# A change to a kernel

A Trainium2 kernel in raw Bass. Each change is traced through the code before it is run; then its result is given, and at the end why.

## The inputs

From the reference program:

~~~python
D_MODEL = 1024
BATCH = 1
SEQ = 512
DEPTH = 2
N_META = 16
BLOCK = 128
N_FRONT = BLOCK - N_META
ROPE_THETA = 500000.0
ROT_FRAC_DIV = 4
EPS = 1e-6
NEG_INF = -1e30
D_FF = 2816
DIFF_HEADS = 4
DIFF_HEAD_DIM = 64
DIFF_V_DIM = 2 * DIFF_HEAD_DIM
DIFF_EPS = 1e-5
MLA_HEADS = 4
MLA_NOPE = 128
MLA_ROPE = 64
MLA_V = 128
MLA_Q_RANK = 256
MLA_KV_RANK = 256
SWA_HEADS = 16
SWA_KV_HEADS = 2
SWA_GROUP = SWA_HEADS // SWA_KV_HEADS
SWA_HEAD_DIM = 64
WINDOW = 128
N_EVEN = (DEPTH + 1) // 2
N_ODD = DEPTH // 2
DIFF_QK_COLS = DIFF_HEADS * 2 * DIFF_HEAD_DIM
DIFF_V_COLS = DIFF_HEADS * DIFF_V_DIM
AB_SPLITS = (DIFF_QK_COLS,
             2 * DIFF_QK_COLS,
             2 * DIFF_QK_COLS + DIFF_V_COLS,
             2 * DIFF_QK_COLS + DIFF_V_COLS + MLA_Q_RANK,
             2 * DIFF_QK_COLS + DIFF_V_COLS + MLA_Q_RANK + MLA_KV_RANK)
AB_IN_COLS = AB_SPLITS[-1] + MLA_ROPE
AB_OUT_COLS = DIFF_V_COLS + MLA_HEADS * MLA_V
SWA_Q_COLS = SWA_HEADS * SWA_HEAD_DIM
~~~

The reference program's inputs, by name, type and shape:

~~~text
x: float32 [1, 512, 1024]
meta_tokens: float32 [16, 1024]
ffn1_norm: float32 [2, 1024]
ffn1_w_gate: float32 [2, 1024, 2816]
ffn1_w_up: float32 [2, 1024, 2816]
ffn1_w_down: float32 [2, 2816, 1024]
mix_norm: float32 [2, 1024]
ab_w_in: float32 [1, 1024, 2112]
diff_lambda_q1: float32 [1, 64]
diff_lambda_k1: float32 [1, 64]
diff_lambda_q2: float32 [1, 64]
diff_lambda_k2: float32 [1, 64]
diff_subln: float32 [1, 128]
mla_q_norm: float32 [1, 256]
mla_w_uq: float32 [1, 256, 768]
mla_kv_norm: float32 [1, 256]
mla_w_ukv: float32 [1, 256, 1024]
ab_w_out: float32 [1, 1024, 1024]
swa_w_qkv: float32 [1, 1024, 1280]
swa_b_qkv: float32 [1, 1280]
swa_sinks: float32 [1, 16]
swa_w_out: float32 [1, 1024, 1024]
swa_b_out: float32 [1, 1024]
ffn2_norm: float32 [2, 1024]
ffn2_w_gate: float32 [2, 1024, 2816]
ffn2_w_up: float32 [2, 1024, 2816]
ffn2_w_down: float32 [2, 2816, 1024]
final_norm: float32 [1024]
~~~

## The kernel

This version passes the check below. Parts that the changes do not touch are left out, as marked.

~~~python
from contextlib import ExitStack
import numpy as np
import concourse.bass as bass
from concourse import mybir
F32 = mybir.dt.float32
F32R = mybir.dt.float32r
BF16 = mybir.dt.bfloat16
ACT = mybir.ActivationFunctionType
ALU = mybir.AluOpType
AX = mybir.AxisListType
P = 128
D = 1024
KD = D // P
META = 16
SEQ = 512
T = META + SEQ
HALF_T = T // 2
F = 2816
FH = F // P // 2
EPS = 1e-6
DIFF_EPS = 1e-5
LAMBDA_INIT = 0.8 - 0.6 * 1.0
DH, DV = 4, 128
MH = 4
MLA_ITEMS = 5 * MH
SH, SD = 16, 64
# ... lines 27 to 32 stand in the diff
NORMS = 7
C_QN, C_KVN, C_SUBLN = NORMS * KD, NORMS * KD + 2, NORMS * KD + 4
C_BQKV = C_SUBLN + 1
C_BOUT = C_BQKV + 10
N_PARAMS = C_BOUT + KD
N_ROW = 4 * 64 + SH
class Span:
    def __init__(self, first):
# ... lines 41 to 44 left out
        else:
            self.width, self.chunks = SEQ, [(0, first)]
            self.stat_starts = [first + P * s for s in range(SEQ // P)]
    def ps(self, pair):
        return pair[:, 0:len(self.chunks), 0:self.width]
    def sb(self, row):
        return row[:, self.first:T].rearrange("p (c n) -> p c n", c=len(self.chunks))
    def ps_at(self, pair, token, n):
        bank = (token - self.first) // self.width
        col = (token - self.first) % self.width
        return pair[:, bank, col:col + n]
ALL = Span(0)
OUT = Span(META)
class Tile:
    def __init__(self, kind, dst, index=0, k=KD, src="x", bias=None):
        self.kind, self.dst, self.index = kind, dst, index
        self.k, self.src, self.bias = k, src, bias
        self.jobs = []
        self.beats = None
        self.aux_ahead = False
    def slot(self):
        return self.o % 2 if self.beats is None or self.aux_ahead else 0
class Item:
    def __init__(self, kind, i, hd, g, p):
        self.kind, self.i, self.hd, self.g, self.p = kind, i, hd, g, p
        self.scale = (192 if kind == "mla" else 64) ** -0.5
# ... lines 71 to 75 left out
            self.blocks = [(0, j, TILE_START[j], j) for j in range(i + 1)]
            per = 4
        self.turns = [self.blocks[j:j + per] for j in range(0, len(self.blocks), per)]
        self.width = META + P * i if i else P
        self.chunks = ([(0, 0, self.width)] if self.width <= 512 else
                       [(c, c * HALF_T, HALF_T) for c in range(2)])
# ... lines 82 to 91 stand in the diff
    for n, unit in enumerate(units[9:]):
# ... lines 93 to 99 stand in the diff
    units += [[Tile("rope_p", "sq", i, bias=2 + i)] for i in range(8)]
    for n, unit in enumerate(units[2:]):
        unit[0].beats = [(), (False, False)] if n == 0 else [(4, 6) if n == 1 else (2, 5), (True, True)]
    units[2][0].aux_ahead = True
    return units
def attention_items(which):
    items = []
    if which == "ab":
        for kind, g0 in (("mla", 0), ("diff", 5)):
# ... lines 109 to 113 left out
def beats_of(items):
    beats = [{} for _ in range(len(items) + 6)]
    for it in items:
# ... lines 117 to 121 left out
        if it.last:
# ... lines 123 to 134 left out
def plan():
# ... lines 136 to 138 left out
    def units(kind, ks, tiles_each, **more):
        st = dict(kind=kind, u0=len(unit_k), o0=at["o"], **more)
# ... lines 141 to 146 left out
    def stats(span, sq):
# ... lines 148 to 151 left out
    def splits_h(st):
        at["norm"] += 1
        st.update(last=True, norm=at["norm"], sq0=at["sq"])
        at["sq"] += KD
    def ffn(n, span):
        at["gated"] = 2 * FH * (n + 1)
        for half in range(2):
            first = half == 0
            units("gu", [KD] * 2 * FH, [1] * 2 * FH, w0=(2 * n + half) * 2 * FH, f0=(2 * n + half) * FH,
                  norm=at["norm"], span=span, stats=stats(span, at["sq"]) if first else None)
            st = units("dn", [FH] * KD, [1] * KD, k=FH, span=span, scale=0.5, weights="dn",
                       w0=(2 * n + half) * KD, act_lo=(2 * n + half + 1) * FH, last=False)
        splits_h(st)
    def projections(which, its_units):
        st = units("proj", [sum(t.k for t in ts) for ts in its_units], [len(ts) for ts in its_units],
                   which=which, units=its_units,
                   pool_from=5 if which == "ab" else 2, norm=at["norm"], act_lo=at["gated"], stats=stats(ALL, at["sq"]))
# ... lines 169 to 220 left out
                it.after = tiles["mv", 3], tiles["mqr", 1], tiles["mv", 3]
# ... lines 222 to 227 left out
        st.update(flat=flat, items=items, beats=beats_of(items), groups=att["g"])
    def out_projection(weights, span, bias):
        st = units("dn", [KD] * KD, [1] * KD, k=KD, span=span, scale=1.0, bias=bias,
                   weights=weights, w0=0, act_lo=None, o_lo=att["g"])
# ... lines 232 to 235 left out
        dn.update(early={c: [k for a, b in blocks for k in a], 1 - c: [k for a, b in blocks for k in b]},
                  early_o_lo=proj["groups"] - (5 if proj["which"] == "ab" else 1))
# ... lines 238 to 253 left out
    stages.append(dict(kind="final", stats=stats(OUT, at["sq"])))
    return stages, unit_k, unit_last
def build(nc, x_t, w_gu, w_dn, w_ab, w_uq, w_ukv, w_abo, w_swa, w_swo, params, row, consts,
# ... lines 257 to 261 left out
    with ctx:
# ... lines 263 to 269 left out
        ROW = T * 4
# ... lines 271 to 284 left out
        rbc = place("rbc", [P, T], F32)
        con = place("con", [P, 3 * P + 2], F32)
        mask_bf = place("mask_bf", [P, 3 * P], BF16)
        par = place("par", [P, N_PARAMS], F32)
# ... lines 289 to 321 left out
        final = place("final", [P, KD, T], F32, at_att + 4 * ROW)
        att = [place(f"att{i}", [P, T], F32, at_att + i * ROW) for i in range(19)]
        mqn, mqr, mkn = att[9:13], att[13:15], att[15:19]
# ... lines 325 to 329 left out
        mv = place("mv", [P, 5, 512], F32, at_att + 19 * ROW + 10240)
# ... lines 331 to 337 left out
        dest = {"dq": dq, "dk": dk, "kr": kr, "mqn": mqn, "mqr": mqr, "mkn": mkn, "dv": dv,
                "mv": mv, "sq": sq, "sk": sk, "sv": sv}
# ... lines 340 to 344 left out
        rbcs = {"x": rbc, "cq": rbc_q, "ckv": rbc_kv}
        dest["craw"] = [craw[:, i, :] for i in range(4)]
# ... lines 347 to 352 left out
        tiles_ps = [ctx.enter_context(nc.psum_tensor(f"tile{i}", [P, 2, 512], F32)) for i in range(2)]
        aux_ps = [ctx.enter_context(nc.psum_tensor(f"aux{i}", [P, 2, 512], F32)) for i in range(2)]
        scores_ps = [tiles_ps[1], aux_ps[0]]
        turn_ps, value_ps = aux_ps[1][:, 0, :], aux_ps[1][:, 1, :]
# ... lines 357 to 359 left out
        def sem(name):
            return ctx.enter_context(nc.semaphore(name))
# ... lines 362 to 367 left out
        tile_out = sem("tile_out")
        aux_full = sem("aux_full")
        aux_out = sem("aux_out")
# ... lines 371 to 396 left out
        sink_exp = sem("sink_exp")
        o_squared = sem("o_squared")
        o_mean = sem("o_mean")
        o_rstd_ready = sem("o_rstd_ready")
        o_taken = sem("o_taken")
        o_ready = sem("o_ready")
# ... lines 403 to 409 stand in the diff
        def landed_count(u):
            return 16 * (u // 2 + 1)
        block = ctx.enter_context(nc.Block())
        @block.sync
        def _(sp):
            sp.dma_start(raw[:, 0, 0:KD * P], w_gu[0, :, :]).then_inc(landed[0], 16)
            sp.dma_start(par[:, :], params).then_inc(params_in, 16)
            for part in range(4):
                ks = slice(part * KD // 4, (part + 1) * KD // 4)
                sp.dma_start(h[:, ks, :], x_t[:, ks, :]).then_inc(h_in[part], 16)
            sp.dma_start(raw[:, 1, 0:KD * P], w_gu[1, :, :]).then_inc(landed[1], 16)
            sp.dma_start(con[:, :], consts).then_inc(consts_in, 16)
            sp.dma_start(mask_bf[:, :], masks).then_inc(consts_in, 16)
            sp.dma_start(lambdas[:, :], row[0:256].partition_broadcast(P)).then_inc(consts_in, 16)
            sp.dma_start(sinks[:, :], row[256:N_ROW].partition_broadcast(P)).then_inc(consts_in, 16)
            sp.dma_start(tab[:, :, :], tables).then_inc(tables_in, 16)
            sources = {"dn": w_dn, "abo": w_abo, "swo": w_swo}
            def load_pairs(src, w0, u0, k, first, last):
                with sp.Fori(first, last) as i:
                    for c in range(2):
                        sp.wait_ge(lo_ready, i * 2 + (u0 + c - 1))
                        sp.dma_start(raw[:, (u0 + c) % 2, 0:k * P],
                                     src[bass.ds(i * 2 + (w0 + c), 1), :, :].rearrange("a p n -> (a p) n")
                                     ).then_inc(landed[(u0 + c) % 2], 16)
            def swap(t):
                sp.wait_ge(tile_out, t.o + 1)
                if t.rope > 1:
                    sp.wait_ge(rope_done, t.rope - 1)
                for start in (0, 64):
                    for to, frm in ((0, 8), (8, 0)):
                        sp.dma_start(swapped[start + to:start + to + 8, :], pre[start + frm:start + frm + 8, :]
                                     ).then_inc(swap_in, 16)
            for st in stages:
                if st["kind"] == "gu":
                    load_pairs(w_gu, st["w0"], st["u0"], KD, 0 if st["u0"] else 1, FH)
                elif st["kind"] == "dn":
                    load_pairs(sources[st["weights"]], st["w0"], st["u0"], st["k"],
                               0 if st["act_lo"] else 2, KD // 2)
                elif st["kind"] == "proj":
# ... lines 449 to 456 left out
                    for n, its_tiles in enumerate(st["units"] + [None]):
                        while loaded < min(n + 4, len(loads)):
                            u = u0 + loaded
                            sp.wait_ge(lo_ready, u - 1)
                            sp.dma_start(raw[:, u % 2, 0:unit_k[u] * P], loads[loaded]).then_inc(landed[u % 2], 16)
                            loaded += 1
# ... lines 463 to 470 stand in the diff
        def _(pe):
            def product(pair, span, blk, slot, x_hi, x_lo, start, stop):
                wh = w_hi[:, slot, blk * P:(blk + 1) * P]
                wl = w_lo[:, slot, blk * P:(blk + 1) * P]
                for n, (w, x) in enumerate(((wh, x_hi), (wh, x_lo), (wl, x_hi))):
                    for bank, t0 in span.chunks:
# ... lines 477 to 479 left out
            def stats_columns(a, span, sq_done):
                pe.wait_ge(summed, sq_done)
                if a >= 2:
                    pe.wait_ge(aux_out, a - 1)
                for j, t0 in enumerate(span.stat_starts):
                    mm = pe.matmul(aux_ps[a % 2][:, 0, j:j + 1], square_sum[:, t0:t0 + P], one_col,
                                   start=True, stop=True)
                mm.then_inc(aux_full, 1)
            def stats_spread(a, span, r):
                pe.wait_ge(rstd_ready, r + 1)
                if a >= 2:
                    pe.wait_ge(aux_out, a - 1)
                for j, t0 in enumerate(span.stat_starts):
                    mm = pe.matmul(span.ps_at(aux_ps[a % 2], t0, P),
                                   rstd[:, j:j + 1].to_broadcast([P, P]), ident, start=True, stop=True)
                mm.then_inc(aux_full, 1)
            def gate_up(st):
                u0, o0, span, norm, s = st["u0"], st["o0"], st["span"], st["norm"], st["stats"]
                first = 0
                if s:
                    for c in range(2):
                        pe.wait_ge(lo_ready, u0 + c + 1)
                        if o0 + c >= 2:
                            pe.wait_ge(tile_out, o0 + c - 1)
                        for k in range(KD):
                            if c == 0:
                                pe.wait_ge(xg_lo_ready, KD * norm + k + 1)
                            mm = product(tiles_ps[(o0 + c) % 2], span, k, (u0 + c) % 2,
# ... lines 508 to 516 left out
                with pe.Fori(first, FH) as f:
                    for c in range(2):
                        pe.wait_ge(lo_ready, f * 2 + (u0 + c + 1))
                        pe.wait_ge(tile_out, f * 2 + (o0 + c - 1))
                        for k in range(KD):
                            mm = product(tiles_ps[(o0 + c) % 2], span, k, (u0 + c) % 2,
                                         xg_hi[:, k, :], xg_lo[:, k, :], k == 0, k == KD - 1)
                        mm.then_inc(tile_full, 1)
            def down(st):
                u0, o0, span, nk = st["u0"], st["o0"], st["span"], st["k"]
                if st["act_lo"]:
                    pe.wait_ge(act_lo_ready, st["act_lo"] - 1)
                else:
                    pe.wait_ge(o_lo, st["o_lo"])
                    for c in range(2):
                        rest = [k for k in range(nk) if k not in st["early"][c]]
                        for k in rest:
                            mm = product(tiles_ps[(o0 + c) % 2], span, k, (u0 + c) % 2,
                                         act_hi[:, k, :], act_lo[:, k, :], False, k == rest[-1])
                        mm.then_inc(tile_full, 1)
                with pe.Fori(0 if st["act_lo"] else 1, KD // 2) as i:
                    for c in range(2):
                        pe.wait_ge(lo_ready, i * 2 + (u0 + c + 1))
                        pe.wait_ge(tile_out, i * 2 + (o0 + c - 1))
# ... lines 541 to 546 left out
            def early_blocks(proj, blocks):
                st = proj["out"]
                for c, k in blocks:
                    if k == st["early"][c][0]:
                        pe.wait_ge(lo_ready, st["u0"] + c + 1)
                        pe.wait_ge(o_lo, st["early_o_lo"])
                        if (st["o0"] + c) % 2 == 0:
                            pe.wait_ge(tile_out, st["o0"])
                            if proj["flat"][-1].jobs:
                                pe.wait_ge(aux_out, proj["flat"][-1].jobs[-1][1] + 1)
                        else:
                            pe.wait_ge(exp_done, proj["last_set"] + 1)
                    product(tiles_ps[(st["o0"] + c) % 2], st["span"], k, (st["u0"] + c) % 2,
                            act_hi[:, k, :], act_lo[:, k, :], k == st["early"][c][0], False)
            def auxiliary(jobs, pair=None):
                for what, a, of in jobs:
                    if what == "columns":
                        stats_columns(a, ALL, of)
                    elif what == "spread":
                        stats_spread(a, ALL, of)
                    else:
                        if of.bias is None:
                            pe.wait_ge(tile_out, of.o + 1)
                        else:
                            pe.wait_ge(biased, of.biased)
                        pe.wait_ge(aux_out, a - 1)
                        to = pair or aux_ps[a % 2]
                        if what == "rotate":
                            rot = rot_m if of.kind == "rope_m" else rot_p
                            for bank, t0 in ALL.chunks:
                                mm = pe.matmul(to[:, bank, 0:HALF_T], rot, pre[:, t0:t0 + HALF_T],
                                               start=True, stop=True)
                        else:
                            for j in range(1, 5):
                                pe.transpose(to[:, 0, (j - 1) * P:j * P],
                                             pre[:, TILE_START[j]:TILE_START[j] + P], ident)
                            mm = pe.transpose(to[:, 1, 0:P], pre[:, 0:P], ident)
                        mm.then_inc(aux_full, 1)
            def scores(it):
                q0 = TILE_START[it.i]
                if it.after:
                    plain, rope, value = it.after
                    if plain:
                        pe.wait_ge(tile_out, plain.o + 1)
                        pe.wait_ge(aux_out, plain.jobs[0][1] + 1)
                    pe.wait_ge(rope_done, rope.rope)
                    pe.wait_ge(aux_out, value.jobs[0][1] + 1)
                    if it.kind == "swa":
                        pe.wait_ge(windows_ready, 1)
                for c, (x, pair, before) in enumerate(it.sets):
# ... lines 597 to 607 left out
                    else:
                        for bank, k0, kn in it.chunks:
                            diagonal = k0 + kn == it.width
                            cols = slot[:, bank, 0:kn]
# ... lines 612 to 624 left out
            def turn_probabilities(it, part):
# ... lines 626 to 632 left out
                for place_in_bank, (kv, _, col, _) in enumerate(it.turns[part]):
                    if it.kind == "swa":
                        src = e_win[:, it.m % 2, kv, col:col + P]
                    elif it.kind == "diff":
                        src = mix[:, it.m % 2, col:col + P]
                    else:
                        src = e_buf[it.m % 2][:, col:col + P]
# ... lines 640 to 685 left out
            def projections(st):
                s, beats = st["stats"], iter(st["beats"])
                n = 0
                for at, its_tiles in enumerate(st["units"]):
# ... lines 690 to 692 left out
                    for t in its_tiles:
                        before = st["flat"][n - 1] if n else None
                        pe.wait_ge(tile_out, t.o if before and before.slot() == t.slot() else t.o - 1)
                        if before and before.beats is not None and before.jobs and not before.aux_ahead:
                            pe.wait_ge(aux_out, before.jobs[-1][1] + 1)
# ... lines 698 to 722 left out
                        if t.beats:
                            if t.beats[1][0]:
                                beat(next(beats))
                            if not t.aux_ahead:
                                auxiliary(t.jobs, tiles_ps[0])
# ... lines 728 to 734 left out
            for st in stages:
                if st["kind"] == "gu":
                    gate_up(st)
                elif st["kind"] == "dn":
                    down(st)
                elif st["kind"] == "proj":
                    projections(st)
                else:
                    s = st["stats"]
                    stats_columns(s["a"], OUT, s["sq"])
                    stats_spread(s["a"] + 1, OUT, s["r"])
        @block.scalar
        def _(act):
            def split_hi(u, k, i=0):
# ... lines 749 to 751 left out
                act.activation(w_hi[:, u % 2, 0:k * P], raw[:, u % 2, 0:k * P], ACT.Copy
                               ).then_inc(hi_ready, 1)
            def residual_hi(norm, d, span):
                row = h[:, bass.ds(d, 1), span.first:T].rearrange("p a n -> p (a n)")
                act.activation(xg_hi[:, bass.ds(d, 1), span.first:T].rearrange("p a n -> p (a n)"), row,
                               ACT.Copy, scale=par[:, bass.ds(d + norm * KD, 1)]).then_inc(xg_hi_ready, 1)
# ... lines 758 to 766 left out
            def gate_up(st):
                u0, o0, f0 = st["u0"], st["o0"], st["f0"]
                span = st["span"]
                def feature(f, i, ks):
                    split_hi(u0 + 2, ks[0], i)
                    act.wait_ge(tile_out, i * 2 + (o0 + 1))
# ... lines 773 to 776 left out
                    act.nop()
                    act.activation(act_hi[:, bass.ds(f, 1), span.first:T].rearrange("p a n -> p (a n)"),
                                   p_buf[:, span.first:T], ACT.Copy).then_inc(act_hi_ready, 1)
# ... lines 780 to 782 left out
            def down(st):
                u0, o0, span = st["u0"], st["o0"], st["span"]
                def pair(i, ks):
                    for c in range(2):
                        if ks:
                            split_hi(u0 + c + 2, ks[c], i)
                        if st["last"] and st["norm"] < NORMS - 1:
# ... lines 790 to 795 stand in the diff
            def exponentials(it):
                for c, (x, pair, _) in enumerate(it.sets):
                    slot = scores_ps[pair]
                    act.wait_ge(max_ready, x + 1)
                    if it.kind == "diff":
                        if it.before[2].kind == "diff":
                            act.wait_ge(mix_ready, it.before[2].mix)
                    elif it.before[2]:
                        act.wait_ge(pt_full, it.before[2].t_end)
                    if it.kind == "swa":
                        lo = 0 if it.i > 1 else P
                        for kv in range(2):
                            k = 2 * it.p + kv
                            ex = act.activation(e_win[:, it.m % 2, kv, lo:2 * P + META],
                                                slot[:, kv, lo:2 * P + META], ACT.Exp,
                                                bias=neg_max[:, it.g % 2, k:k + 1], scale=it.scale,
                                                accum_out=row_sum[:, it.g % 2, k:k + 1])
                    else:
                        k = 2 * it.p + c
                        e = (e_diff[it.m % 2][c] if it.kind == "diff" else e_buf[it.m % 2])[:, :]
                        if len(it.chunks) == 1:
                            dst, src = e[:, 0:it.width], slot[:, 0, 0:it.width]
                        else:
                            dst = e[:, 0:it.width].rearrange("p (c n) -> p c n", c=2)
                            src = slot[:, :, 0:HALF_T]
                        ex = act.activation(dst, src, ACT.Exp, bias=neg_max[:, it.g % 2, k:k + 1],
                                            scale=it.scale, accum_out=row_sum[:, it.g % 2, k:k + 1])
                    ex.then_inc(exp_done, 1)
# ... lines 824 to 829 stand in the diff
                keys = sk[0]
                for kv in range(2):
                    half = slice(64 * kv, 64 * (kv + 1))
                    act.activation(sk_win[half, kv, :, 2 * P:2 * P + META],
                                   keys[half, 0:META].unsqueeze(1).to_broadcast([64, 4, META]), ACT.Copy)
                    for i in range(1, 5):
                        lo = 0 if i > 1 else P
                        k0 = TILE_START[i] - P + lo
                        cp = act.activation(sk_win[half, kv, i - 1, lo:2 * P],
                                            keys[half, k0:k0 + 2 * P - lo], ACT.Copy)
                cp.then_inc(windows_ready, 1)
            def copy_probabilities(it, part):
                pt = (pt_swa if it.kind == "swa" else pt_ab)[:, it.m % 2, :]
                if part == 0 and it.before[2]:
                    act.wait_ge(pv_done, it.before[2].n + 1)
                act.wait_ge(pt_full, it.t0 + part + 1)
                pos, nb = it.turns[part][0][1], len(it.turns[part])
                act.activation(pt[:, pos * P:(pos + nb) * P], turn_ps[:, 0:nb * P], ACT.Copy
                               ).then_inc(pt_out, 1)
            def output_squares(it):
# ... lines 850 to 856 left out
                act.activation(o_mse[:, :], o_ms[:, :], ACT.Copy, scale=1.0 / DV, bias=DIFF_EPS
                               ).then_inc(o_mean, 1)
            def output_hi(it):
                act.wait_ge(o_turned, it.g + 1)
                src = output_ps(it)
                if it.i == 0:
                    k0 = 0 if it.kind == "diff" else 4
                    dst = act_hi[:, k0:k0 + 4, 0:META]
                    src = src.rearrange("p (f q) -> p f q", q=P)[:, :, 0:META]
                else:
                    dst = act_hi[:, it.hd + (4 if it.kind == "mla" else 0), META:T]
                if it.kind == "diff":
                    act.activation(dst, src, ACT.Copy, scale=gain_sub[:, 0:1]).then_inc(o_hi, 1)
                else:
                    act.activation(dst, src, ACT.Copy).then_inc(o_hi, 1)
# ... lines 872 to 885 left out
            def projections(st):
                beats = iter(st["beats"])
                for at, its_tiles in enumerate(st["units"]):
                    u = st["u0"] + at
                    for _ in (its_tiles[0].beats or [()])[0]:
                        beat(next(beats))
# ... lines 892 to 897 stand in the diff
                    for t in its_tiles:
                        if t.kind == "low_rank":
                            act.wait_ge(tile_out, t.o + 1)
                            col = (C_QN, C_QN + 1, C_KVN, C_KVN + 1)[t.index]
                            act.activation(act_hi[:, t.index, :], craw[:, t.index, :], ACT.Copy,
                                           scale=par[:, col:col + 1]).then_inc(low_hi_ready, 1)
                            act.wait_ge(summed, t.sq - 1)
                            act.activation(square[:, :], craw[:, t.index, :], ACT.Square
# ... lines 906 to 908 left out
                for steps in beats:
                    beat(steps)
            for st in stages:
                if st["kind"] == "gu":
                    gate_up(st)
                elif st["kind"] == "dn":
# ... lines 915 to 920 stand in the diff
            def step(ins):
                steps[0] += 1
                ins.then_inc(vec_step, 1)
                dve.wait_ge(vec_step, steps[0])
            def split_lo(u, k, i=0):
                dve.wait_ge(hi_ready, i * 2 + (u + 1))
                dve.tensor_tensor(w_lo[:, u % 2, 0:k * P], raw[:, u % 2, 0:k * P],
                                  w_hi[:, u % 2, 0:k * P], ALU.subtract).then_inc(lo_ready, 1)
            def residual_lo(norm, d, span):
                dve.wait_ge(xg_hi_ready, d + (norm * KD + 1))
                cols = slice(span.first, T)
                dve.scalar_tensor_tensor(
                    out=xg_lo[:, bass.ds(d, 1), cols].rearrange("p a n -> p (a n)"),
                    in0=h[:, bass.ds(d, 1), cols].rearrange("p a n -> p (a n)"),
                    scalar=par[:, bass.ds(d + norm * KD, 1)],
                    in1=xg_hi[:, bass.ds(d, 1), cols].rearrange("p a n -> p (a n)"),
                    op0=ALU.mult, op1=ALU.subtract).then_inc(xg_lo_ready, 1)
            def residual_square(sq0, d, span):
                row = h[:, bass.ds(d, 1), span.first:T].rearrange("p a n -> p (a n)")
                dve.wait_ge(summed, d + sq0)
                dve.tensor_tensor(square[:, span.first:T], row, row, ALU.mult).then_inc(squared, 1)
            def stats_mean(a, span, n_features):
                dve.wait_ge(aux_full, a + 1)
                n = len(span.stat_starts)
                dve.tensor_scalar(mean_sq[:, 0:n], aux_ps[a % 2][:, 0, 0:n], 1.0 / n_features, EPS,
                                  ALU.mult, ALU.add).then_inc(aux_out, 1)
            def stats_take(a, span, dst):
                dve.wait_ge(aux_full, a + 1)
                dve.tensor_copy(span.sb(dst[:, :]), span.ps(aux_ps[a % 2])).then_inc(aux_out, 1)
                dve.wait_ge(aux_out, a + 1)
# ... lines 951 to 964 left out
            for n in range(2):
                step(dve.tensor_tensor(lam_prod[:, :], lambdas[:, 128 * n:128 * n + 64],
                                       lambdas[:, 128 * n + 64:128 * n + 128], ALU.mult))
# ... lines 968 to 974 left out
            step(dve.tensor_scalar(gain_sub[:, :], par[:, C_SUBLN:C_SUBLN + 1], 1.0 - LAMBDA_INIT, None,
                                   ALU.mult))
            step(dve.memset(swapped[:, :], 0.0))
            step(dve.tensor_scalar(neg_sink[:, :], sinks[:, :], -1.0, None, ALU.mult))
            def gate_up(st):
                u0, o0, f0, span, s = st["u0"], st["o0"], st["f0"], st["span"], st["stats"]
                cols = slice(span.first, T)
# ... lines 982 to 984 left out
                def feature(f, i, ks):
                    pair = [tiles_ps[(o0 + c) % 2] for c in range(2)]
                    dve.wait_ge(tile_full, i * 2 + (o0 + 1))
                    dve.tensor_tensor(span.sb(g_buf[:, :]), span.ps(pair[0]), span.sb(rbc[:, :]), ALU.mult
                                      ).then_inc(tile_out, 1)
                    split_lo(u0 + 2, ks[0], i)
                    dve.wait_ge(tile_full, i * 2 + (o0 + 2))
                    dve.tensor_tensor(span.sb(u_buf[:, :]), span.ps(pair[1]), span.sb(rbc[:, :]), ALU.mult
                                      ).then_inc(tile_out, 1)
                    dve.wait_ge(silu_ready, i + (f0 + 1))
                    dve.wait_ge(tile_out, i * 2 + (o0 + 2))
# ... lines 996 to 1006 left out
            def down(st):
                u0, o0, span = st["u0"], st["o0"], st["span"]
                def pair(i, ks):
                    for c in range(2):
                        d = i * 2 + c
                        row = span.sb(h[:, bass.ds(d, 1), :].rearrange("p a n -> p (a n)"))
                        ps = span.ps(tiles_ps[(o0 + c) % 2])
                        dve.wait_ge(tile_full, i * 2 + (o0 + c + 1))
# ... lines 1015 to 1022 left out
                        ins.then_inc(tile_out, 1)
                        if st["last"]:
                            dve.wait_ge(tile_out, i * 2 + (o0 + c + 1))
# ... lines 1026 to 1035 left out
            def place_turned(t, part):
                dst = dest[t.dst][t.index]
                if t.dst in ("dk", "kr"):
                    dve.wait_ge(zeroed, ZEROED["late" if t.dst == "dk" and t.index > 1 else "ab"])
# ... lines 1040 to 1046 left out
            def rotate_partial(t):
                dve.wait_ge(tile_out, t.o + 1)
# ... lines 1049 to 1052 left out
            def auxiliary(jobs, pair=None):
                for what, a, of in jobs:
                    src = pair or aux_ps[a % 2]
                    if what == "columns":
                        stats_mean(a, ALL, 256)
                    elif what == "spread":
                        stats_take(a, ALL, rbc_q if of == stats_of_ab + 1 else rbc_kv)
                    elif what == "rotate":
                        dve.wait_ge(tile_out, of.o + 1)
                        cos, sin = (cos_m, sin_m) if of.kind == "rope_m" else (cos_p, sin_p)
                        step(dve.tensor_tensor(turned[:, :], pre[:, :], cos, ALU.mult))
                        dve.wait_ge(aux_full, a + 1)
                        dve.tensor_tensor(ALL.sb(pre[:, :]), ALL.ps(src), ALL.sb(sin), ALU.mult
                                          ).then_inc(aux_out, 1)
                        dve.wait_ge(aux_out, a + 1)
                        place_turned(of, pre)
                    else:
                        dst = dest[of.dst]
                        dve.wait_ge(zeroed, ZEROED["swa" if of.dst == "sv" else "ab"])
                        cols = slice(of.index * P, (of.index + 1) * P)
                        dve.wait_ge(aux_full, a + 1)
                        dve.tensor_copy(dst[0:META, 0, cols], src[0:META, 1, 0:P])
                        dve.tensor_copy(dst[:, 1:5, cols],
                                        src[:, 0, :].rearrange("p (j n) -> p j n", j=4)
                                        ).then_inc(aux_out, 1)
            def maxima(it):
                for c, (x, pair, _) in enumerate(it.sets):
                    slot = scores_ps[pair]
                    dve.wait_ge(scores_full, x + 1)
                    if it.kind == "swa":
# ... lines 1083 to 1086 left out
                        dve.scalar_tensor_tensor(out=neg_max[:, it.g % 2, k], in0=row_max[:, it.g % 2, k],
                                                 scalar=-it.scale,
                                                 in1=neg_sink[:, 2 * it.hd:2 * it.hd + 2],
                                                 op0=ALU.mult, op1=ALU.min).then_inc(max_ready, 1)
                    else:
                        k = 2 * it.p + c
                        src, axis = ((slot[:, 0, 0:it.width], AX.X) if len(it.chunks) == 1 else
                                     (slot[:, :, 0:HALF_T], AX.XY))
                        step(dve.tensor_reduce(row_max[:, it.g % 2, k:k + 1], src, axis, ALU.max))
                        dve.tensor_scalar(neg_max[:, it.g % 2, k:k + 1], row_max[:, it.g % 2, k:k + 1],
                                          -it.scale, None, ALU.mult).then_inc(max_ready, 1)
# ... lines 1098 to 1103 left out
            def combine(it):
# ... lines 1105 to 1113 left out
                dve.scalar_tensor_tensor(out=mix[:, it.m % 2, 0:w], in0=e_diff[it.m % 2][1][:, 0:w],
                                         scalar=coef[:, 1:2], in1=e_diff[it.m % 2][0][:, 0:w],
                                         op0=ALU.mult, op1=ALU.add).then_inc(mix_ready, 1)
# ... lines 1117 to 1132 left out
            def output_norm(it):
                dve.wait_ge(o_rstd_ready, it.g - 4)
                o = o_nat[:, :].rearrange("p (f d) -> p f d", d=P)
                dve.tensor_tensor(o, o, o_rstd[:, :].unsqueeze(2).to_broadcast([P, 4, P]), ALU.mult
                                  ).then_inc(o_ready, 1)
            def output_lo(it):
                dve.wait_ge(o_hi, it.g + 1)
                src = output_ps(it)
                if it.i == 0:
                    k0 = 0 if it.kind == "diff" else 4
                    hi, lo = (x[:, k0:k0 + 4, 0:META] for x in (act_hi, act_lo))
                    src = src.rearrange("p (f q) -> p f q", q=P)[:, :, 0:META]
                else:
                    hi, lo = (x[:, it.hd + (4 if it.kind == "mla" else 0), META:T] for x in (act_hi, act_lo))
                if it.kind == "diff":
                    dve.scalar_tensor_tensor(out=lo, in0=src, scalar=gain_sub[:, 0:1], in1=hi,
                                             op0=ALU.mult, op1=ALU.subtract).then_inc(o_lo, 1)
                else:
                    dve.tensor_tensor(lo, src, hi, ALU.subtract).then_inc(o_lo, 1)
# ... lines 1152 to 1157 left out
            def projections(st):
                turned_last, to_rotate = 0, None
                s, beats = st["stats"], iter(st["beats"])
                stats_mean(s["a"], ALL, D)
                stats_take(s["a"] + 1, ALL, rbc)
                for at, its_tiles in enumerate(st["units"]):
                    u = st["u0"] + at
                    for t in its_tiles:
# ... lines 1166 to 1171 left out
                        pair = tiles_ps[t.slot()]
                        dve.wait_ge(tile_full, t.o + 1)
                        if t.kind.startswith("rope") or t.kind == "value":
                            dst = pre
                        else:
                            dst = dest[t.dst][t.index]
                        r = rbcs[t.src]
                        if dst is pre and turned_last:
                            dve.wait_ge(rope_done, turned_last)
                        dve.tensor_tensor(ALL.sb(dst[:, :]), ALL.ps(pair), ALL.sb(r[:, :]), ALU.mult
                                          ).then_inc(tile_out, 1)
                        if t.bias is not None:
                            col = C_BQKV + t.bias
                            dve.wait_ge(tile_out, t.o + 1)
                            dve.tensor_scalar(pre[:, :], pre[:, :], par[:, col:col + 1], None, ALU.add
# ... lines 1187 to 1189 left out
                            beat(next(beats))
                        if t is its_tiles[-1] and at < st["pool_from"]:
                            split_lo(u + 2, unit_k[u + 2])
                        if t.kind == "low_rank":
                            col = (C_QN, C_QN + 1, C_KVN, C_KVN + 1)[t.index]
                            dve.wait_ge(low_hi_ready, t.low)
# ... lines 1196 to 1202 stand in the diff
                            turned_last = t.rope
                        if t.beats and t.beats[1][1]:
                            beat(next(beats))
                for steps in beats:
                    beat(steps)
            dve.wait_ge(tables_in, 16)
            for st in stages:
                if st["kind"] == "gu":
                    gate_up(st)
                elif st["kind"] == "dn":
                    down(st)
                elif st["kind"] == "proj":
                    projections(st)
# ... lines 1216 to 1227 stand in the diff
            def sum_squares(sq0, n, span, taken):
                if taken:
                    pool.wait_ge(aux_full, taken)
                cleared[0] += 1
                pool.memset(square_sum[:, :], 0.0).then_inc(sum_clear, 1)
                pool.wait_ge(sum_clear, cleared[0])
                cols = slice(span.first, T)
                with pool.Fori(0, n) as d:
                    pool.wait_ge(squared, d + (sq0 + 1))
                    pool.tensor_tensor(square_sum[:, cols], square_sum[:, cols], square[:, cols], ALU.add
                                       ).then_inc(summed, 1)
                    pool.wait_ge(summed, d + (sq0 + 1))
            def rstd_of(a, r, n):
                pool.wait_ge(aux_out, a + 1)
                pool.tensor_tensor(rstd[:, 0:n], mean_sq[:, 0:n], minus_half.to_broadcast([P, n]), ALU.pow
                                   ).then_inc(rstd_ready, 1)
            def zeros(*rows):
                for row in rows:
                    zero_steps[0] += 1
                    pool.memset(row, 0.0).then_inc(zeroed, 1)
                    pool.wait_ge(zeroed, zero_steps[0])
            def halves(*pairs):
                return [row for a, b in pairs for row in (a[64:P, :], b[0:64, :])]
# ... lines 1251 to 1266 left out
            def projections(st, taken):
                beats = iter(st["beats"])
                for at, its_tiles in enumerate(st["units"]):
                    u = st["u0"] + at
                    for t in its_tiles:
                        if t.kind == "low_rank" and t.index % 2 == 1:
                            sum_squares(t.sq - 2, 2, ALL, taken)
                            a = t.jobs[-1][1]
                            rstd_of(a, stats_of_ab + 1 + t.index // 2, 6)
                            taken = a + 1
                        if t.beats:
                            for _ in t.beats[0]:
# ... lines 1279 to 1284 left out
                        elif t is its_tiles[-1] and at >= st["pool_from"]:
# ... lines 1286 to 1291 left out
            for st in stages:
                s = st.get("stats")
# ... lines 1294 to 1296 left out
                if st["kind"] == "proj":
                    pool.wait_ge(act_lo_ready, st["act_lo"])
                    if st["which"] == "ab":
                        zeros(dv[:, 0, :], mv[:, 0, :], *halves(kr[0], *dk[0:2]))
                    else:
                        zeros(sv[:, 0, :], e_win[:, :, :, 2 * P + META:3 * P],
                              sk_win[64:P, 0, :, :], sk_win[0:64, 1, :, :])
                if st["kind"] == "dn" and st["last"]:
                    if not st["act_lo"]:
                        pool.wait_ge(o_lo, st["o_lo"])
# ... lines 1307 to 1312 stand in the diff
    rot = np.zeros((2, P, P), f)
    for n, half in ((0, 8), (1, 32)):
        for start in (0, 64):
            for j in range(half):
                rot[n, start + half + j, start + j] = 1.0
                rot[n, start + j, start + half + j] = 1.0
    con = np.concatenate([np.eye(P, dtype=f), rot[0], rot[1], np.ones((P, 1), f),
                          np.full((P, 1), -0.5, f)], axis=1)
    tab = np.zeros((P, 4, T), f)
    pos = np.arange(T, dtype=f)
    for n, width in ((0, 16), (1, 64)):
        inv = np.power(f(500000.0), -np.arange(0, width, 2, dtype=f) / f(width)).astype(f)
        ang = pos[:, None] * inv[None, :]
        cos, sin = np.cos(ang).astype(f), np.sin(ang).astype(f)
# ... lines 1327 to 1334 left out
    q, k = np.arange(P)[:, None], np.arange(P)[None, :]
    masks = np.concatenate([np.eye(P), np.where(k > q, 0.0, MASKED), np.where(k <= q, 0.0, MASKED)],
                           axis=1).astype(mybir.dt.np(BF16))
    return con, tab, masks
def kernel(**inputs):
    from concourse import bacc
    from concourse.bass_utils import run_bass_kernel_spmd
    x = {k: np.asarray(v) for k, v in inputs.items()}
    def units(w):
        kk, m = w.shape
        return np.ascontiguousarray(w.reshape(kk // P, P, m // P, P).transpose(2, 1, 0, 3)
                                    ).reshape(m // P, P, kk)
    def cols(v):
        return v.reshape(-1, P).T
    gu, dn = [], []
    for layer, name in ((0, "ffn1"), (0, "ffn2"), (1, "ffn1"), (1, "ffn2")):
        pair = np.stack([units(x[name + "_w_gate"][layer]), units(x[name + "_w_up"][layer])], axis=1)
        gu.append(pair.reshape(2 * pair.shape[0], P, D))
        down = x[name + "_w_down"][layer]
        dn += [units(down[half * FH * P:(half + 1) * FH * P]) for half in range(2)]
    w = x["ab_w_in"][0]
    cut = np.split(w, [512, 1024, 1536, 1792, 2048], axis=1)
# ... lines 1357 to 1365 stand in the diff
                                    ).reshape(len(t) // n, P, n * 256)
    def by_pair(v):
        lead = v.shape[:-1]
        q = v[..., :1024].reshape(*lead, 2, 8, 64)
        q = np.swapaxes(q, -3, -2).reshape(*lead, 1024)
        return np.concatenate([v[..., 1024:], q], axis=-1)
    swo = np.swapaxes(x["swa_w_out"][0].reshape(2, 8, 64, D), 0, 1).reshape(D, D)
    norms = [x["ffn1_norm"][0], x["mix_norm"][0], x["ffn2_norm"][0], x["ffn1_norm"][1],
             x["mix_norm"][1], x["ffn2_norm"][1], x["final_norm"]]
    params = np.concatenate([cols(v) for v in norms] +
                            [cols(x["mla_q_norm"][0]), cols(x["mla_kv_norm"][0]), cols(x["diff_subln"][0]),
                             cols(by_pair(x["swa_b_qkv"][0])), cols(x["swa_b_out"][0])], axis=1)
    row = np.concatenate([x["diff_lambda_q1"][0], x["diff_lambda_k1"][0], x["diff_lambda_q2"][0],
                          x["diff_lambda_k2"][0], x["swa_sinks"][0].reshape(2, 8).T.reshape(-1)])
    tokens = np.concatenate([x["meta_tokens"], x["x"][0]], axis=0)
    con, tab, masks = shape_constants()
    arrays = {
        "x_t": tokens.T.reshape(KD, P, T).transpose(1, 0, 2),
        "w_gu": np.concatenate(gu), "w_dn": np.concatenate(dn), "w_ab": units(w_ab),
        "w_uq": grouped(uq, 3), "w_ukv": grouped(ukv, 4), "w_abo": units(x["ab_w_out"][0]),
        "w_swa": units(by_pair(x["swa_w_qkv"][0])), "w_swo": units(swo),
        "params": params, "row": row, "consts": con, "tables": tab, "masks": masks,
# ... lines 1388 to 1390 left out
    for name, a in arrays.items():
        arrays[name] = np.ascontiguousarray(a)
        args[name] = nc.dram_tensor(name, a.shape, mybir.dt.from_np(a.dtype), kind="ExternalInput").ap()
    args["out"] = nc.dram_tensor("out", (P, KD, SEQ), F32, kind="ExternalOutput").ap()
    build(nc, **args)
    got = run_bass_kernel_spmd(nc, [arrays], core_ids=[0]).results[0]["out"]
    return np.ascontiguousarray(got.transpose(2, 1, 0).reshape(1, SEQ, D))
~~~

## The check

Each version is built for the chip and then run in the instruction-level simulator with its race detector on. The run must end, and the outputs must be finite and agree with the reference within bounds. A version can fail by a data race, a semaphore race, a deadlock, NaN or inf, wrong values, a read of memory that it has not written, or a refusal by the build. The simulator fills memory that was never written with NaN and refuses most reads of bytes that still belong to an earlier tile.

## Change 1, to the kernel above

~~~diff
--- before.py
+++ after.py
@@ -27,6 +27,7 @@
 KT_MAX = FH
 SPREAD_AT = 2
 LATE = KD - 2
+POOL_FINAL = 2
 ZEROED = {"ab": 8, "late": 12, "swa": 16}
 TILE_START = [0] + [META + P * i for i in range(4)]
 MASKED = -1e30
@@ -82,10 +83,10 @@
 def ab_units():
     units = [[Tile("low_rank", "craw", i)] for i in range(4)]
     units += [[Tile("rope_m", "kr")]]
-    uq = [Tile("plain", "mqn", i, 2, "cq") for i in range(4)]
-    uq += [Tile("rope_m", "mqr", i, 2, "cq") for i in range(2)]
-    ukv = [Tile("plain", "mkn", i, 2, "ckv") for i in range(4)]
-    ukv += [Tile("value", "mv", i, 2, "ckv") for i in range(4)]
+    qn = [Tile("plain", "mqn", i, 2, "cq") for i in range(4)]
+    qr = [Tile("rope_m", "mqr", i, 2, "cq") for i in range(2)]
+    uq = [qn[0], qr[0], qn[1], qn[2], qr[1], qn[3]]
+    ukv = [t for i in range(4) for t in (Tile("plain", "mkn", i, 2, "ckv"), Tile("value", "mv", i, 2, "ckv"))]
     units += [uq[0:3], uq[3:6], ukv[0:4], ukv[4:8]]
     for i in range(4):
         units += [[Tile("rope_s", "dq", i)], [Tile("rope_s", "dk", i)], [Tile("value", "dv", i)]]
@@ -93,7 +94,7 @@
         if unit[0].kind == "value":
             unit[0].beats = [(4,) if n < 9 else (), (True, True)]
         else:
-            unit[0].beats = [(3, 6) if 0 < n < 9 else (4,), (True, False)]
+            unit[0].beats = [(3, 6) if 0 < n < 9 else (6,) if n == 0 else (4,), (True, False)]
     return units
 def swa_units():
     units = [[Tile("rope_p", "sk", bias=0)], [Tile("value", "sv", bias=1)]]
@@ -403,7 +404,9 @@
         o_turned = sem("o_turned")
         o_hi = sem("o_hi")
         o_lo = sem("o_lo")
+        final_gained = sem("final_gained")
         final_ready = sem("final_ready")
+        final_pool = sem("final_pool")
         zeroed = sem("zeroed")
         stored = sem("stored")
         vec_step = sem("vec_step")
@@ -463,8 +466,11 @@
                         for t in its_tiles or []:
                             if t.kind == "rope_s":
                                 swap(t)
-            for d in range(KD):
-                sp.wait_ge(final_ready, d + 1)
+            for d in (2, 3, 0, 4, 5, 1, 6, 7):
+                if d < POOL_FINAL:
+                    sp.wait_ge(final_pool, d + 1)
+                else:
+                    sp.wait_ge(final_ready, d - POOL_FINAL + 1)
                 sp.dma_start(out[:, d, :], final[:, d, META:T]).then_inc(stored, 16)
             sp.wait_ge(stored, 16 * KD)
         @block.tensor
@@ -790,6 +796,14 @@
                             act.wait_ge(tile_out, i * 2 + (o0 + c + 1))
                             act.nop()
                             residual_hi(st["norm"], i * 2 + c, span)
+                        elif st["last"]:
+                            act.wait_ge(tile_out, i * 2 + (o0 + c + 1))
+                            act.nop()
+                            row = h[:, bass.ds(i * 2 + c, 1), META:T].rearrange("p a n -> p (a n)")
+                            gained = final[:, bass.ds(i * 2 + c, 1), META:T].rearrange("p a n -> p (a n)")
+                            act.activation(gained, row, ACT.Copy,
+                                           scale=par[:, bass.ds(i * 2 + ((NORMS - 1) * KD + c), 1)]
+                                           ).then_inc(final_gained, 1)
                 with act.Fori(0, KD // 2 - 1) as i:
                     pair(i, (st["k"], st["k"]))
                 pair(KD // 2 - 1, unit_k[u0 + KD:u0 + KD + 2])
@@ -824,6 +838,14 @@
                 if it.kind == "swa" and it.last:
                     act.wait_ge(sink_sum, it.hd + 1)
                     act.activation(sink_e[:, :], sink_s[:, :], ACT.Exp).then_inc(sink_exp, 1)
+            def take_values(t):
+                dst, (_, a, _) = dest[t.dst], t.jobs[0]
+                cols = slice(t.index * P, (t.index + 1) * P)
+                src = tiles_ps[0]
+                act.wait_ge(aux_full, a + 1)
+                act.activation(dst[0:META, 0, cols], src[0:META, 1, 0:P], ACT.Copy)
+                act.activation(dst[:, 1:5, cols], src[:, 0, :].rearrange("p (j n) -> p j n", j=4),
+                               ACT.Copy).then_inc(aux_out, 1)
             def key_windows(t):
                 act.wait_ge(rope_done, t.rope)
                 act.wait_ge(zeroed, ZEROED["swa"])
@@ -892,6 +914,8 @@
                     after = (its_tiles[0].beats or [(), ()])[1]
                     if any(after):
                         beat(next(beats))
+                    if its_tiles[0].beats and its_tiles[0].kind == "value":
+                        take_values(its_tiles[0])
                     split_hi(u + 2, unit_k[u + 2])
                     if at == 1 and st["which"] == "swa":
                         key_windows(st["flat"][0])
@@ -915,6 +939,11 @@
                     down(st)
                 elif st["kind"] == "proj":
                     projections(st)
+                else:
+                    a = st["stats"]["a"] + 1
+                    act.wait_ge(aux_full, a + 1)
+                    act.activation(rbc[:, META:T], aux_ps[a % 2][:, 0, 0:SEQ], ACT.Copy
+                                   ).then_inc(final_gained, 1)
         @block.vector
         def _(dve):
             steps = [0]
@@ -1196,7 +1225,8 @@
                             dve.scalar_tensor_tensor(out=act_lo[:, t.index, :], in0=craw[:, t.index, :],
                                                      scalar=par[:, col:col + 1], in1=act_hi[:, t.index, :],
                                                      op0=ALU.mult, op1=ALU.subtract).then_inc(low_lo_ready, 1)
-                        auxiliary(t.jobs, None if t.beats is None else aux_ps[1] if t.aux_ahead else tiles_ps[0])
+                        if not (t.beats and t.kind == "value"):
+                            auxiliary(t.jobs, None if t.beats is None else aux_ps[1] if t.aux_ahead else tiles_ps[0])
                         if t.kind == "rope_s":
                             to_rotate = t
                         if t.kind.startswith("rope"):
@@ -1216,12 +1246,10 @@
                 else:
                     s = st["stats"]
                     stats_mean(s["a"], OUT, D)
-                    stats_take(s["a"] + 1, OUT, rbc)
-                    for d in range(KD):
-                        col = (NORMS - 1) * KD + d
-                        dve.scalar_tensor_tensor(out=final[:, d, META:T], in0=h[:, d, META:T],
-                                                 scalar=par[:, col:col + 1], in1=rbc[:, META:T],
-                                                 op0=ALU.mult, op1=ALU.mult).then_inc(final_ready, 1)
+                    dve.wait_ge(final_gained, KD + 1)
+                    for d in range(POOL_FINAL, KD):
+                        dve.tensor_tensor(final[:, d, META:T], final[:, d, META:T], rbc[:, META:T], ALU.mult
+                                          ).then_inc(final_ready, 1)
         @block.gpsimd
         def _(pool):
             cleared, zero_steps = [0], [0]
@@ -1307,6 +1335,12 @@
                     sum_squares(st["sq0"], KD, st["span"], taken)
                 elif st["kind"] == "proj":
                     taken = projections(st, taken)
+                elif st["kind"] == "final":
+                    pool.wait_ge(final_gained, KD + 1)
+                    for d in range(POOL_FINAL):
+                        pool.tensor_tensor(final[:, d, META:T], final[:, d, META:T], rbc[:, META:T], ALU.mult
+                                           ).then_inc(final_pool, 1)
+                        pool.wait_ge(final_pool, d + 1)
     return nc
 def shape_constants():
     f = np.float32
@@ -1357,9 +1391,9 @@
     by_head = [part[:, P * i:P * (i + 1)] for i in range(4) for part in cut[0:3]]
     w_ab = np.concatenate([cut[3], cut[4], cut[5], cut[5]] + by_head, axis=1)
     uq = x["mla_w_uq"][0].reshape(256, MH, 192)
-    uq = np.concatenate([uq[:, :, :128].reshape(256, 512), uq[:, :, 128:].reshape(256, 256)], axis=1)
-    ukv = x["mla_w_ukv"][0].reshape(256, MH, 256)
-    ukv = np.concatenate([ukv[:, :, :128].reshape(256, 512), ukv[:, :, 128:].reshape(256, 512)], axis=1)
+    uq = np.concatenate([part for i in (0, 2) for part in
+                         (uq[:, i, :128], uq[:, i, 128:], uq[:, i + 1, 128:], uq[:, i + 1, :128])], axis=1)
+    ukv = x["mla_w_ukv"][0]
     def grouped(w, n):
         t = units(w)
         return np.ascontiguousarray(t.reshape(len(t) // n, n, P, 256).transpose(0, 2, 1, 3)
~~~

### Trace

1. Hunks in order.
   - `POOL_FINAL = 2`.
   - `ab_units`: tile order becomes qn0, qr0, qn1 / qn2, qr1, qn3, then kn0, v0, kn1, v1 / kn2, v2, kn3, v3. The beat position of unit 9 goes from 4 to 6.
   - New semaphores `final_gained`, `final_pool`.
   - SP: final stores in the order 2,3,0,4,5,1,6,7.
   - ACT `down`: writes `final` from `h` and `par` in the last stage.
   - ACT `take_values`: reads `tiles_ps[0]`, writes `dv`, increments `aux_out`.
   - ACT final stage: `aux_ps` to `rbc`.
   - DVE: skips `auxiliary` for value tiles with beats; finishes rows 2 to 7.
   - Pool: finishes rows 0 and 1.
   - Host: `uq` and `ukv` columns reordered.

2. Host order against tile order. For i=0 the list gives nope0 (128), rope0 (64), rope1 (64), nope1 (128); for i=2 the same with heads 2 and 3. That is 768 columns, six units: mqn0, mqr0, mqn1, mqn2, mqr1, mqn3, which matches `uq`. Raw `mla_w_ukv` is 256 columns per head, nope then value, so its units are kn0, v0, kn1, v1, and so on, matching `ukv`. `grouped` still takes 3 and 4, and the units still have k sums of 6, 6, 8, 8. Closed.

3. Do `pre` and the waits survive the new order? A value or rope tile writes `pre`; in these units DVE runs `auxiliary(t.jobs...)` before its next tile, and for a value waits `aux_full`, so the transposes of v0 are over before v1 overwrites `pre`. After qr1, v0 meets `dve.wait_ge(rope_done, turned_last)`. `it.after = tiles["mv", 3], tiles["mqr", 1], tiles["mv", 3]` names the last tile of the block, so `tile_out` covers all of mqn and mkn; mqr1 is still the last rope among them. The `zeroed` count of 8 is dv 1, mv 1, kr halves 2, dk halves 4. The PE lines 698 to 722 that place auxiliary work of tiles without beats are left out.

4. The beat at 6. Unit 9 is dq0 with KD=8 blocks, so position 6 exists and the number of beats stays one. The first scores wait for mv3's `aux_out`; a later beat can only come further behind mv3's transposes. Closed.

5. `take_values`: is the data ready and the destination zeroed? Units 11, 14, 17, 20 hold dv0 to dv3. PE waits `tile_out, of.o + 1`, transposes `pre` into `tiles_ps[0]`, and increments `aux_full`; ACT waits `aux_full, a + 1`. ACT does not wait on `zeroed`, though Pool memset `dv[:, 0, :]`. DVE waited `zeroed` 8 for kr and mv before producing dv0's `tile_out`, PE waited for that, and ACT waits for PE. The memset is ordered by this chain. The shapes are 16 rows by 128, and [P,4,128] from a 512-column bank. ScalarE may read PSUM, and `dv` is in SBUF, so the operands are legal.

6. Who may overwrite `pre` and `tiles_ps[0]` now that DVE skips the job? The next tile on PE waits `pe.wait_ge(aux_out, before.jobs[-1][1] + 1)`, met by ACT's increment after both copies. DVE writes `pre` for dq1 only after dq1's `tile_full`, later on PE than the transposes; the Trainium skill's TensorE page says MATMULs start and complete in order. `scores_ps` uses `tiles_ps[1]` and `aux_ps[0]`, and turns use `aux_ps[1]`, so bank pair 0 has no other user at that time. Closed.

7. Can mixed increments on `aux_out` confuse a wait? Let mv3 be job A. DVE increments to A+1; ACT then gives A+2 for dv0. ACT needs PE's dv0 transposes, PE needs dv0's `tile_out`, and DVE produces that after taking mv3. So DVE's A+1 is first. dv0 to dv3 are all ACT's, in queue order. Next, `early_blocks` waits for `flat[-1].jobs[-1][1] + 1`, dv3, on the even slot before PE can reach the following statistics job, where DVE increments again. Each switch of engine is ordered.

8. Does `take_values` before `split_hi(u + 2)` close a cycle? ACT waits for PE's transposes; PE first does its beat for `beats[1][0]`, as ACT has. PE needs no lo weights of u+2 there: unit u is finished and u+1 was split one unit earlier. DVE makes `tile_out` before its own beat, and for these units (at ≥ 5) it does no `split_lo`. Pool does, after `hi_ready`. A cycle would need Pool to place that split before a beat PE is already waiting on; lines 1279 to 1284 and the beat bodies are left out. The printed lines show none. ACT's second beat of the (True, True) pair stands in lines left out as well.

9. Consumers of `dv`: `scores` waits `aux_out, value.jobs[0][1] + 1` before any item using that head, and ACT now supplies that value after its second copy. Only the second copy increments; the Trainium skill's PSUM page gives the ScalarE queue as strict FIFO, and `take_values` keeps both copies on it.

10. ACT in the last `down`. The norm rises once per `splits_h`: 1, 2, 3, 4, 5, 6, so only the last ffn has norm 6 and takes the `elif`. Trips i=0: c=0,1 read h rows 0,1 with par 48,49; i=1: rows 2,3; last i=3: rows 6,7 with par 54,55. Each waits `tile_out, i * 2 + (o0 + c + 1)`, which DVE gives after writing the h row, followed by a nop as before `residual_hi`. Eight increments on `final_gained`.

11. Is `final` free that early? It lies at `at_att + 4 * ROW` for eight rows, over att[4] to att[11]. Its attention readers were finished before the last ffn. Whether an ffn work buffer shares those rows is in lines 289 to 321, left out; printed placements show only attention tensors there.

12. Final stage. PE's spread job waits `aux_out` at s["a"], already passed, and fills `aux_ps[a % 2]` bank 0, 512 columns for OUT. ACT waits `aux_full, a + 1`, then writes `rbc[:, META:T]`. Earlier DVE readers of `rbc` in gate_up preceded `tile_out` values ACT has waited for. The ninth increment follows. The removed `stats_take` also removed one `aux_out` increment; Pool's `rstd_of` needs only the columns one, still made by `stats_mean`, and nothing later waits.

13. DVE and Pool wait `final_gained, KD + 1` = 9, the total, all from ACT. DVE handles rows 2 to 7, Pool rows 0 and 1: disjoint, in place, all SBUF. SP waits row 2 → `final_ready` 1, row 3 → 2, row 0 → `final_pool` 1, row 4 → 3, row 5 → 4, row 1 → 2, row 6 → 5, row 7 → 6. Every count is produced, and `stored` reaches 128 as waited. The product h·gain·rbc is only split over two instructions.

14. Weighing: no fault follows from printed lines. The riskiest access is ACT's early write of `final` inside the last ffn, closed for `h` by the `tile_out` wait but for aliasing only by placements not printed; next is `take_values`, closed by `act.wait_ge(aux_full, a + 1)` and PE's `aux_out` wait. The forecast is a pass, with hidden aliasing or a Pool-side cycle as the remaining risk.

Verdict before the run: it passes the check (chance of passing: 82 in 100).

### Result

The version passed the check.

## Why change 1 passed

A near version failed with a data race:

~~~text
PsumBankConflict: PSUM bank conflict (core 0): DVE READ(aux0) and the earlier Activation READ(aux0) both use PSUM bank 4, partitions 0-31, and nothing orders them: the earlier instruction is Activation instruction #842 and engine DVE is only synchronized with Activation instructions through #841.
Prior Instruction I-8458 : ACT Activation wait:S[aux_full]>=39 out=[dt.float32@rbc_59_set+16:[[528, 128], [1, 512]]] in=[dt.float32@aux0_set:[[1024, 128], [1, 512]], 0, 1, 0] func=ActivationFunctionType.Copy  update:S[final_gained]++1
[cut]
~~~

From that version to this one:

~~~diff
--- before.py
+++ after.py
@@ -1247,9 +1247,7 @@
                     s = st["stats"]
                     stats_mean(s["a"], OUT, D)
-                    dve.wait_ge(aux_full, s["a"] + 2)
-                    dve.wait_ge(final_gained, KD)
-                    rstd_ps = aux_ps[(s["a"] + 1) % 2][:, 0, 0:SEQ]
+                    dve.wait_ge(final_gained, KD + 1)
                     for d in range(POOL_FINAL, KD):
-                        dve.tensor_tensor(final[:, d, META:T], final[:, d, META:T], rstd_ps, ALU.mult
+                        dve.tensor_tensor(final[:, d, META:T], final[:, d, META:T], rbc[:, META:T], ALU.mult
                                           ).then_inc(final_ready, 1)
         @block.gpsimd
~~~

The closing stage could most easily break where ScalarE and VectorE meet. ACT's last instruction, `act.activation(rbc[:, META:T], aux_ps[a % 2][:, 0, 0:SEQ], ACT.Copy`, reads PSUM and writes `rbc`. The last `down` gives eight increments of `final_gained` and this copy gives the ninth, all on one queue. `dve.wait_ge(final_gained, KD + 1)` therefore waits for 9 and covers both the gained rows and the copy. Pool waits for 9 too, and both engines then read only SBUF.

The near version let DVE wait for `KD`, which is 8, and read `rstd_ps` from the same bank. The message matches: ACT's copy waits for `aux_full` at 39, so a is 38 and the pair is `aux0`. DVE is synchronized through #841, the eighth increment, while #842 is the copy. Both read bank 4, partitions 0-31, unordered.

The deciding rule is in the message and in the Trainium skill's PSUM page: two different engines on one bank and quadrant conflict, even when both only read. This version differs in both respects: the wait counts the copy, and the operand is `rbc`. DVE's remaining PSUM read there, `stats_mean`, uses the other pair, `aux1`. A chip run is not run.

The trace in hindsight. The forecast was right. Step 13 decided it: 9 is the total of `final_gained`, all from ACT, and the multiplies are "all SBUF". Step 12 put the ninth increment on the PSUM copy. Neither step asked whether ACT and DVE could share a PSUM bank in the final stage, the fault the near version shows, and step 14 ranked other accesses as riskiest. Steps 3, 8 and 11 rested partly on left-out lines, and step 9 on item fields for the diff heads that are not printed. The pass settles, for the simulator, the doubts about aliasing of `final` and a cycle through Pool's splits.

To carry over. When a final stage moves a PSUM evacuation to another engine, check that every remaining reader of that bank on a different engine is ordered against the evacuation itself, for instance by waiting for its own increment, not just for the increments before it, because two reads by different engines also conflict.
